# A change to a kernel

A Trainium2 kernel in Tile for eight cores. Each change is traced through the code before it is run; then its result is given, and at the end why.

## The inputs

From the reference program:

~~~python
D_MODEL = 2048
BATCH = 1
SEQ = 256
DEPTH = 1
CHUNK = 64
EPS = 1e-6
MIX_WIDTH = D_MODEL
RET_HEAD_DIM = 128
RET_WIDTH = MIX_WIDTH // 2
RET_HEADS = RET_WIDTH // RET_HEAD_DIM
ROPE_BASE = 10000.0
SWA_HEAD_DIM = 64
SWA_WIDTH = MIX_WIDTH - RET_WIDTH
SWA_HEADS = SWA_WIDTH // SWA_HEAD_DIM
SWA_GQA_RATIO = 8
SWA_KV_HEADS = SWA_HEADS // SWA_GQA_RATIO
SWA_WINDOW = 128
WINDOW_CHUNKS = SWA_WINDOW // CHUNK
RET_COLS = 4 * RET_WIDTH
SWA_Q_COLS = SWA_HEADS * SWA_HEAD_DIM
SWA_KV_COLS = SWA_KV_HEADS * SWA_HEAD_DIM
SWA_COLS = SWA_Q_COLS + 2 * SWA_KV_COLS
IN_COLS = RET_COLS + SWA_COLS
D_FF = ((8 * D_MODEL // 3 + 255) // 256) * 256
CONV_WIDTH = 3
NEG_INF = -1e30
kernel_name = "hybrid_retention_swa_sink_convglu"
_drawn_inputs = setup_float32
def setup_float32(seed: int = 0) -> dict:
    key = jax.random.key(0)
    ks = jax.random.split(key, 13)
    f32 = jnp.float32
    nrm = lambda k, shape: jax.random.normal(k, shape, f32)
    return {
        "x": nrm(ks[0], (BATCH, SEQ, D_MODEL)),
        "ln1": 1.0 + 0.02 * nrm(ks[1], (DEPTH, D_MODEL)),
        "w_in": nrm(ks[2], (DEPTH, D_MODEL, IN_COLS)) * D_MODEL ** -0.5,
        "b_swa": 0.02 * nrm(ks[3], (DEPTH, SWA_COLS)),
        "ret_gn": 1.0 + 0.02 * nrm(ks[4], (DEPTH, RET_WIDTH)),
        "sinks": nrm(ks[5], (DEPTH, SWA_HEADS)),
        "w_out": nrm(ks[6], (DEPTH, MIX_WIDTH, D_MODEL)) * MIX_WIDTH ** -0.5,
        "ln2": 1.0 + 0.02 * nrm(ks[7], (DEPTH, D_MODEL)),
        "w_ffn_in": nrm(ks[8], (DEPTH, D_MODEL, 2 * D_FF)) * D_MODEL ** -0.5,
        "conv_w": nrm(ks[9], (DEPTH, CONV_WIDTH, D_FF)) * CONV_WIDTH ** -0.5,
        "conv_b": 0.02 * nrm(ks[10], (DEPTH, D_FF)),
        "w_ffn_out": nrm(ks[11], (DEPTH, D_FF, D_MODEL)) * D_FF ** -0.5,
        "ln_f": 1.0 + 0.02 * nrm(ks[12], (D_MODEL,)),
    }
def setup_float32(seed=0):
    import zlib
    import numpy as np
    out = dict(_drawn_inputs(seed))
    spreads = {}
    factors = {'ln1': 2.961,
     'b_swa': 12.85,
     'ret_gn': 6.66,
     'sinks': 64.0,
     'ln2': 10.507,
     'conv_b': 14.99,
     'ln_f': 8.467}
    for name, (base, spread) in spreads.items():
        noise = np.random.default_rng([zlib.crc32(name.encode()), seed]).standard_normal(out[name].shape)
        drawn = base * np.exp(spread * noise) if base else spread * noise
        out[name] = __import__('jax').numpy.asarray(drawn.astype(out[name].dtype))
    for name, factor in factors.items():
        out[name] = (out[name] * factor).astype(out[name].dtype)
    return out
def setup_inputs():
    return {k: jnp.asarray(v).astype(jnp.bfloat16) for k, v in setup_float32(0).items()}
~~~

## The kernel

This version passes the check below.

~~~python
import contextlib
import ml_dtypes
import numpy as np
import concourse.bass as bass
from concourse import mybir
from concourse.kernels.custom_comms.operand import DstId, remote_transfer
from concourse.libnrt import PhysicalAddress, get_dma_mask_from_physical, logical_to_physical_core_id
ACT = mybir.ActivationFunctionType
ALU = mybir.AluOpType
AXX = mybir.AxisListType.X
BF = mybir.dt.bfloat16
F32 = mybir.dt.float32
R8 = ("core_a", "core_b", "hbm")
C8 = ("hbm", "core_a", "core_b")
EPS = 1e-6
D = 2048
KT = 16
KI = 8
FS = 704
NB = 6
GROUPS = ((0, 128), (128, 64), (192, 64))
def col_block(r):
    return (r % 2) * 4 + r // 2
def input_shard_spec():
    return {
        "x": (None, None, "hbm"),
        "w_in": (None, "hbm", None),
        "ln1": (None, "hbm"),
        "ret_gn": (None, R8),
        "sinks": (None, R8),
        "w_out": (None, None, C8),
        "ln2": (None, C8),
        "conv_w": (None, None, R8),
        "conv_b": (None, R8),
        "w_ffn_out": (None, None, C8),
        "ln_f": (C8,),
    }
def _tables():
    half = 64
    inv = 10000.0 ** (-np.arange(half, dtype=np.float64) / half)
    ang = np.arange(256, dtype=np.float64)[:, None] * inv[None, :]
    cs = np.stack([np.cos(ang), np.sin(ang)], axis=1)
    cs = cs.reshape(2, 128, 2, 64).transpose(1, 0, 2, 3).reshape(128, 256).astype(np.float32)
    lg = np.log1p(-np.exp2(-5.0 - np.arange(8, dtype=np.float64)))
    i = np.arange(128)
    dist = np.abs(i[:, None] - i[None, :])
    ok = (i[:, None] // 64) <= (i[None, :] // 64)
    sc = 128.0 ** -0.5
    diag = np.exp(lg[:, None, None] * dist) * ok * sc
    off = np.exp(lg[:, None, None] * (128 + i[None, None, :] - i[None, :, None])) * sc
    dec = np.concatenate([off, diag], axis=2).astype(np.float32)
    dec = dec.reshape(8 * 128, 256)
    ident = np.eye(128, dtype=np.float32)
    im = np.zeros((2, 772), np.float32)
    im[0, :64] = 1
    im[1, 64:128] = 1
    NEG = -1e30
    m0 = im[:, 128:386].reshape(2, 2, 129)
    m1 = im[:, 386:772].reshape(2, 2, 193)
    m0[0, :, 64:128] = NEG
    m1[0, :, 128:192] = NEG
    m1[1, :, 0:64] = NEG
    return cs, dec, ident, im
def kernel(tc, ins, outs):
    nc = tc.nc
    cs_np, dec_np, id_np, im_np = _tables()
    bf = lambda a: a.astype(ml_dtypes.bfloat16)
    tf_d = nc.inline_tensor(np.concatenate([cs_np, id_np], axis=1), name="tf_tab")
    id_d = nc.inline_tensor(bf(id_np), name="id_tab")
    dec_d = nc.inline_tensor(bf(dec_np), name="dec_tab")
    im_d = nc.inline_tensor(bf(im_np), name="im_tab")
    x = ins["x"]
    w_in = ins["w_in"]
    POOL = mybir.EngineType.Pool
    SYNC = mybir.DependencyInfo(mybir.DependencyClass.Sync, mybir.DependencyReason.DATA)
    with contextlib.ExitStack() as es:
        es.enter_context(tc.manual_schedule(engines={mybir.EngineType.PE, mybir.EngineType.SP, POOL, mybir.EngineType.DVE, mybir.EngineType.Activation}))
        pid_e = nc.tensor.partition_id()
        wp = es.enter_context(tc.sbuf_pool(name="weights", bufs=1))
        cp = es.enter_context(tc.sbuf_pool(name="consts", bufs=1))
        sp = es.enter_context(tc.sbuf_pool(name="acts", bufs=1))
        tp = es.enter_context(tc.sbuf_pool(name="tmp", bufs=2))
        pp = es.enter_context(tc.psum_pool(name="ps", bufs=1))
        def bank(i, shape, dt, name):
            return pp.tile(shape, dt, tag=f"bank{i}", name=name)
        xn = [sp.tile([128, 1024], BF, name=f"xn{h}") for h in range(2)]
        idb_t = cp.tile([128, 128], BF, name="idb")
        idb = idb_t[:]
        vec = cp.tile([8, 128], BF, name="vec")
        nc.sync.dma_start(out=xn[0][:], in_=x[0, 0:128, :])
        nc.scalar.dma_start(out=idb, in_=id_d[:, :])
        nc.sync.dma_start(out=xn[1][:], in_=x[0, 128:256, :])
        nc.scalar.dma_start(out=vec[:], in_=ins["ln1"][0, :].rearrange("(k p) -> k p", p=128))
        pid_sp = nc.sync.partition_id()
        win = wp.tile([128, KI, 6, 256], BF, tag="big", name="win")
        pair = pid_sp // 2
        w_ret = w_in[0, :, 0:4096].rearrange("(k p) (g m c) -> k p g m c", p=128, m=4, c=256)
        w_q = w_in[0, :, 4096:5120].rearrange("(k p) (m c) -> p k m c", p=128, c=256)
        w_kv = w_in[0, :, 5120:5376].rearrange("(k p) c -> p k c", p=128)
        def load_ret(k):
            return win[:, k, 0:4, :], w_ret[k, :, :, bass.ds(pair, 1), :].rearrange("p g m c -> p (g m) c")
        for k0, n in ((0, 2), (2, 2), (4, 4)):
            (nc.sync if k0 else nc.scalar).dma_start(out=win[:, k0 : k0 + n, 5, :], in_=w_kv[:, k0 : k0 + n, :])
            nc.sync.dma_start(out=win[:, k0 : k0 + n, 4, :], in_=w_q[:, k0 : k0 + n, bass.ds(pair, 1), :].rearrange("p k m c -> p (k m) c"))
        for k in range(5):
            dst, src = load_ret(k)
            nc.sync.dma_start(out=dst, in_=src)
        bsr = cp.tile([1, 256], BF, name="bsr")
        im = cp.tile([128, 772], BF, name="im")
        nc.gpsimd.memset(im[:], 0.0)
        snk = cp.tile([2, 2], BF, name="snk")
        gnr = cp.tile([1, 128], BF, name="gnr")
        def small_loads():
            pid = nc.scalar.partition_id()
            nc.scalar.dma_start(out=bsr[:, 0:128], in_=ins["b_swa"][0:1, bass.ds(pid * 128, 128)])
            kvb = ins["b_swa"][0:1, 1024:1280].rearrange("o (a c) -> o a c", a=2)
            nc.scalar.dma_start(out=bsr[:, 128:256].rearrange("p (a c) -> p a c", a=2), in_=kvb[:, :, bass.ds((pid // 4) * 64, 64)])
            nc.scalar.dma_start(out=im[0:2, :], in_=im_d[:, :])
            nc.scalar.dma_start(out=snk[:], in_=ins["sinks"][0, :].partition_broadcast(2))
            nc.scalar.dma_start(out=gnr[:], in_=ins["ret_gn"][0:1, :])
        queue = []
        def later(dst, src):
            queue.append((dst, src))
        gate = []
        def issue(n):
            for dst, src in queue[:n]:
                d = nc.sync.dma_start(out=dst, in_=src)
                for g in gate:
                    tc.add_manual_dep(d.ins, g.ins.name, SYNC, reason="load after an exchange")
                gate.clear()
            del queue[:n]
        for k in range(5, KI):
            later(*load_ret(k))
        tf = cp.tile([128, 384], F32, name="tf")
        later(tf[:], tf_d[:, :])
        cs = tf[:, 0:256].rearrange("p (h a c) -> p h a c", h=2, a=2)
        idf = tf[:, 256:384]
        dec_t = cp.tile([128, 256], BF, name="dec")
        dec = dec_t[:]
        later(dec, dec_d[bass.ds(pid_sp * 128, 128), :])
        masks = [im[:, 128:386].rearrange("p (a b) -> p a b", a=2), im[:, 386:772].rearrange("p (a b) -> p a b", a=2)]
        wo = wp.tile([128, KT, 256], BF, name="wo")
        wout = [(wo[:, k0 : k0 + 4, :], ins["w_out"][0, 128 * k0 : 128 * k0 + 512, :].rearrange("(k p) c -> p k c", p=128)) for k0 in range(0, 16, 4)]
        for q in (2, 3, 0, 1):
            later(*wout[q])
        n_tables = len(queue) - 2
        cvw = cp.tile([4, FS], BF, name="cvw")
        l2r = cp.tile([2, 128], BF, name="l2r")
        lnf = cp.tile([128, 256], BF, name="lnf")
        small = [
            (cvw[0:3, :], ins["conv_w"][0, :, :]),
            (cvw[3:4, :], ins["conv_b"][0:1, :]),
            (l2r[:], ins["ln2"][0, :].rearrange("(k p) -> k p", p=128)),
            None,
            None,
            (lnf[:], ins["ln_f"][:].partition_broadcast(128)),
        ]
        wf = wp.tile([128, KT, 2, FS], BF, name="wf")
        for c0, c1, n in ((0, 384, 2), (384, 704, 4)):
            for k0 in range(0, 16, n):
                for ab in range(2):
                    src = ins["w_ffn_in"][0, 128 * k0 : 128 * (k0 + n), bass.ds(pid_sp * FS + (5632 * ab + c0), c1 - c0)]
                    later(wf[:, k0 : k0 + n, ab, c0:c1], src.rearrange("(k p) c -> p k c", p=128))
        first = queue[n_tables + 2 :]
        del queue[n_tables + 2 :]
        queue.extend(d or first.pop(0) for d in small)
        queue.extend(first)
        wz = cp.tile([128, 512], BF, name="wz")
        nc.vector.memset(wz[:], 0.0)
        def warm(ps, n):
            for _ in range(n):
                nc.tensor.matmul(ps, lhsT=wz[:, 0:128], rhs=wz[:, 0 : ps.shape[1]], start=True, stop=True)
        warm(bank(5, [128, 512], F32, "warm0")[:], 4)
        vt0 = cp.tile([128, 8], F32, name="vt0")
        def rsqrt_into(out, ms):
            return nc.gpsimd.tensor_tensor(out=out, in0=ms, in1=nhalf[:, 0 : ms.shape[1]], op=ALU.pow)
        ssqr = sp.tile([128, 2], F32, name="ssqr")
        precs = sp.tile([128, 2, 256], BF, name="precs")
        prec = [sp.tile([128, 512], BF, name=f"prec{h}") for h in range(2)]
        mixs = sp.tile([128, 2, 128], BF, name="mixs")
        mixr = [sp.tile([128, 128], BF, name=f"mixr{h}") for h in range(2)]
        mixs_all = sp.tile([128, 8, 2, 128], BF, name="mixs_all")
        mixr_all = [sp.tile([128, 8, 128], BF, name=f"mixr_all{h}") for h in range(2)]
        hall = [sp.tile([128, 8, 2, 128], BF, name=f"hall{h}") for h in range(2)]
        sqall = [sp.tile([128, 8], F32, name=f"sqall{h}") for h in range(2)]
        gall = [[sp.tile([128, 8, 2, 128], BF, name=f"gall{h}{i}") for i in range(3)] for h in range(2)]
        fin = [sp.tile([128, 8, 256], BF, name=f"fin{h}") for h in range(2)]
        finq = [sp.tile([128, 24], F32, name=f"finq{h}") for h in range(2)]
        shared = [ssqr, precs, *prec, mixs_all, *mixr_all, *hall, *sqall, *gall[0], *gall[1], *fin, *finq]
        cc = es.enter_context(tc.collective(replica_groups=[list(range(8))], shared_outs=[t[:] for t in shared], sems=19))
        def core_of(arm, rank):
            node = arm.logical - arm.logical % 8
            pa = PhysicalAddress.from_phys(logical_to_physical_core_id(node + rank, 0, trn_type="TRN2"))
            return pa, get_dma_mask_from_physical(arm.pa.phys, pa.phys)
        def to_partner(*sends):
            for arm in tc.SwitchCoreId([POOL], n=128):
                pa, mask = core_of(arm, arm.logical % 8 ^ 1)
                nq = bin(mask).count("1")
                for dst, src, sem in sends:
                    cc.remote_dma_fused(
                        [remote_transfer(dst_ids=[DstId(rid=pa.rid, pnc=pa.pnc)], dma_engine_mask=mask, remote_sem=cc.sems[sem].sem, src=src, dst=dst)]
                    )
            for dst, src, sem in sends:
                cc.wait_inc(cc.sems[sem], nq, acquire=[dst])
        def allgather(dst, src, sem):
            n = cc.remote_dma_broadcast_einops(dst, src, remote_sem=cc.sems[sem], repeat="R p f -> S p R f")
            cc.wait_inc(cc.sems[sem], n, acquire=[dst])
        ssq = sp.tile([128, 2], F32, name="ssq")
        xT = []
        for h in range(2):
            junk = tp.tile([128, 1024], BF, tag="junk", bufs=1, name=f"junk{h}")
            nc.scalar.activation(junk[:], xn[h][:], ACT.Square, accum_out=ssq[:, h : h + 1])
            t = sp.tile([128, KI, 128], BF, name=f"xT{h}")
            for q in range(0, KI, 4):
                ps = bank((7, 6, 5, 7)[2 * h + q // 4], [128, 4, 128], BF, f"xtp{h}{q}")
                for k in range(q, q + 4):
                    nc.tensor.transpose(ps[:, k - q, :], xn[h][:, 128 * k : 128 * k + 128], idb)
                if h == 0 and q == 0:
                    vps = bank(2, [128, 8], BF, "vps")
                    nc.tensor.transpose(vps[:], vec[:], idb[0:8, 0:8])
                    nc.vector.tensor_copy(vt0[:], vps[:])
                nc.vector.tensor_tensor(out=t[:, q : q + 4], in0=ps[:], in1=vt0[:, q : q + 4].unsqueeze(2).to_broadcast([128, 4, 128]), op=ALU.mult)
            xT.append(t)
        small_loads()
        to_partner((ssqr[:], ssq[:], 12))
        ones_r = cp.tile([1, 128], BF, name="ones_r")
        nc.vector.memset(ones_r[:], 1.0)
        ones_b = cp.tile([128, 1], BF, name="ones_b")
        nc.vector.memset(ones_b[:], 1.0)
        ones_f = cp.tile([128, 128], F32, name="ones_f")
        nc.vector.memset(ones_f[:], 1.0)
        nidb = cp.tile([128, 128], BF, name="nidb")
        nc.vector.tensor_scalar(out=nidb[:], in0=idb, scalar1=-1.0, scalar2=None, op0=ALU.mult)
        nhalf = cp.tile([128, 2], F32, name="nhalf")
        nc.vector.memset(nhalf[:], -0.5)
        rs1, rs1e, rs1h = [], [], []
        def row_scales():
            ss1 = sp.tile([128, 2], F32, name="ss1")
            nc.vector.tensor_tensor(out=ss1[:], in0=ssq[:], in1=ssqr[:], op=ALU.add)
            ms1 = sp.tile([128, 2], F32, name="ms1")
            nc.vector.tensor_scalar(out=ms1[:], in0=ss1[:], scalar1=1.0 / D, scalar2=EPS, op0=ALU.mult, op1=ALU.add)
            rsq1 = sp.tile([128, 2], F32, name="rsq1")
            rsqrt_into(rsq1[:], ms1[:])
            rsq1h = sp.tile([128, 2], F32, name="rsq1h")
            nc.vector.tensor_scalar(out=rsq1h[:], in0=rsq1[:], scalar1=0.5, scalar2=None, op0=ALU.mult)
            rs1[:] = [rsq1[:, h : h + 1] for h in range(2)]
            rsq1e = sp.tile([128, 2], F32, name="rsq1e")
            nc.vector.tensor_scalar(out=rsq1e[:], in0=rsq1[:], scalar1=0.125, scalar2=None, op0=ALU.mult)
            rs1e[:] = [rsq1e[:, h : h + 1] for h in range(2)]
            rs1h[:] = [rsq1h[:, h : h + 1] for h in range(2)]
        csr = []
        def rope_table(h):
            c = sp.tile([128, 2, 64], F32, name=f"csr{h}")
            nc.vector.tensor_scalar(out=c[:], in0=cs[:, h], scalar1=rs1[h], scalar2=None, op0=ALU.mult)
            csr.append(c)
        own = (pid_e % 2) * 128
        oth = 128 - own
        kvc = (pid_e // 4) * 64
        P1, P2, PO = [], [], []
        for h in range(2):
            PO.append(bank(3 * h, [128, 4, 128], F32, f"PO_{h}"))
            P2.append(bank(3 * h + 1, [128, 512], F32, f"P2_{h}"))
            P1.append(bank(3 * h + 2, [128, 4, 128], F32, f"P1_{h}"))
        def project_swa(h, k):
            lt, sk = xT[h][:, k, :], dict(skip_group_check=True)
            nc.tensor.matmul(P2[h][:, 256:384], lhsT=lt, rhs=win[:, k, 4, bass.ds(oth, 128)], start=k == 0, stop=k == KI - 1, **sk)
            kv = win[:, k, 5, :].rearrange("p (a c) -> p a c", a=2)
            nc.tensor.matmul(P2[h][:, 128:256], lhsT=lt, rhs=kv[:, :, bass.ds(kvc, 64)], start=False, stop=False, **sk)
            nc.tensor.matmul(P2[h][:, 0:128], lhsT=lt, rhs=win[:, k, 4, bass.ds(own, 128)], start=False, stop=False, **sk)
        def project(h, k):
            nc.tensor.matmul(PO[h][:], lhsT=xT[h][:, k, :], rhs=win[:, k, 0:4, bass.ds(oth, 128)], start=k == 0, stop=k == KI - 1)
        def project_own(h, k):
            nc.tensor.matmul(P1[h][:], lhsT=xT[h][:, k, :], rhs=win[:, k, 0:4, bass.ds(own, 128)], start=k == 0, stop=False, skip_group_check=True)
        psend = []
        bsw = cp.tile([128, 256], BF, name="bsw")
        def send_swa():
            t = sp.tile([128, 2, 256], BF, name="psends")
            gate.append(nc.scalar.copy(t[:, 0, :], P2[0][:, 128:384]))
            gate.append(nc.vector.tensor_copy(t[:, 1, :], P2[1][:, 128:384]))
            to_partner((precs[:], t[:], 17))
        def send(h):
            t = sp.tile([128, 512], BF, name=f"psend{h}")
            src = PO[h][:].rearrange("p g c -> p (g c)")
            gate.append(nc.vector.tensor_copy(t[:], src) if h else nc.scalar.copy(t[:], src))
            psend.append(t)
            if h:
                to_partner(*((prec[i][:], psend[i][:], 13 + i) for i in range(2)))
        def bias_rows():
            bp = bank(7, [128, 256], F32, "bp")
            nc.tensor.matmul(bp[:], lhsT=ones_r[:], rhs=bsr[:], start=True, stop=True)
            nc.vector.tensor_scalar(out=bsw[:, 0:128], in0=bp[:, 0:128], scalar1=0.125, scalar2=None, op0=ALU.mult)
            nc.vector.tensor_copy(bsw[:, 128:256], bp[:, 128:256])
            for h in range(2):
                nc.vector.tensor_copy(masks[h][0:2, :, 128 + 64 * h], snk[:])
        def accumulate_swa(h):
            sk = dict(skip_group_check=True)
            nc.tensor.matmul(P2[h][:, 0:128], lhsT=idb, rhs=precs[:, h, 128:256], start=False, stop=False, **sk)
            nc.tensor.matmul(P2[h][:, 128:256], lhsT=idb, rhs=precs[:, h, 0:128], start=False, stop=True, **sk)
        def accumulate_ret(h):
            nc.tensor.matmul(P1[h][:].rearrange("p g c -> p (g c)"), lhsT=idb, rhs=prec[h][:, 0:512], start=False, stop=True, skip_group_check=True)
        gnc = cp.tile([128, 1], F32, name="gnc")
        vN, kT_r, kT_s, sw = [], [], [], []
        p_sb = [sp.tile([128, 2, 130 + 128 * h], BF, name=f"p_sb{h}") for h in range(2)]
        nc.vector.memset(p_sb[1][:], 0.0)
        qzs = [sp.tile([128, 2, 128], BF, name=f"qz{h}") for h in range(2)]
        for h in range(2):
            nc.vector.memset(qzs[h][:], 0.0)
        gates, tanhs, values = [], [], []
        def retention(h):
            P = P1[h][:].rearrange("p g c -> p (g c)")
            qk = P[:, 0:256].rearrange("p (a b c) -> p (a b) c", a=2, b=2)
            A = tp.tile([128, 2, 2, 64], BF, tag="rA", name=f"rA{h}")
            B = tp.tile([128, 2, 2, 64], BF, tag="rB", name=f"rB{h}")
            f4 = lambda t: t[:].rearrange("p a b c -> p (a b) c")
            v = sp.tile([128, 128], BF, name=f"vN{h}")
            values.append(lambda: nc.scalar.activation(v[:], P[:, 256:384], ACT.Copy, scale=rs1[h]))
            vN.append(v)
            th = tp.tile([128, 128], F32, tag="th", name=f"th{h}")
            tg = tp.tile([128, 128], F32, tag="tg", name=f"tg{h}")
            def tanh_gate():
                nc.scalar.activation(th[:], P[:, 384:512], ACT.Tanh, scale=rs1h[h])
                nc.gpsimd.tensor_scalar(out=tg[:], in0=th[:], scalar1=1.0, scalar2=rs1h[h], op0=ALU.add, op1=ALU.mult)
            tanhs.append(tanh_gate)
            nc.vector.tensor_tensor(out=f4(A), in0=qk, in1=csr[h][:, 0, :].unsqueeze(1).to_broadcast([128, 4, 64]), op=ALU.mult)
            yield "1"
            nc.vector.tensor_tensor(out=f4(B), in0=qk, in1=csr[h][:, 1, :].unsqueeze(1).to_broadcast([128, 4, 64]), op=ALU.mult)
            yield "1b"
            tps = bank((0, 3)[h], [128, 2, 128], F32, f"rtp{h}")
            sk = dict(skip_group_check=True)
            for a in range(2):
                nc.tensor.matmul(tps[:, a, :], lhsT=A[:, a].rearrange("p b c -> p (b c)"), rhs=idb, start=a == 0, stop=False, **sk)
            for a in range(2):
                nc.tensor.matmul(tps[64:128, a, :], lhsT=B[:, a, 0, :], rhs=idb, start=False, stop=a == 1, **sk)
                nc.tensor.matmul(tps[0:64, a, :], lhsT=B[:, a, 1, :], rhs=nidb[:], start=False, stop=a == 1, **sk)
            qkT = sp.tile([128, 2, 128], BF, name=f"qkT{h}")
            nc.scalar.copy(qkT[:], tps[:])
            kT_r.append(qkT)
            yield "3"
            sg = tp.tile([128, 128], F32, tag="sg", name=f"sg{h}")
            gates.append(lambda: nc.vector.tensor_tensor(out=sg[:], in0=P[:, 384:512], in1=tg[:], op=ALU.mult))
            sps = bank((7, 2)[h], [128, 2, 128], F32, f"rs{h}")
            for s in range(h + 1):
                j = s + 1 - h
                nc.tensor.matmul(sps[:, j, :], lhsT=kT_r[s][:, 1, :], rhs=qkT[:, 0, :], start=True, stop=True)
            yield "5"
            pt = tp.tile([128, 2, 128], BF, tag="rpt", name=f"rpt{h}")
            j0 = 1 - h
            nc.vector.tensor_tensor(out=pt[:, j0:, :], in0=sps[:, j0:, :], in1=dec.rearrange("p (a b) -> p a b", a=2)[:, j0:, :], op=ALU.mult)
            yield "6"
            ops = bank((6, 3)[h], [128, 128], F32, f"ro{h}")
            for s in range(h + 1):
                nc.tensor.matmul(ops[:], lhsT=pt[:, s + 1 - h, :], rhs=vN[s][:], start=s == 0, stop=s == h)
            yield "7"
            st = tp.tile([128, 6], F32, tag="bnst", name=f"bnst{h}")
            nc.vector.bn_stats(st[:], ops[:])
            yield "8"
            mv = tp.tile([128, 2], F32, tag="bnmv", name=f"bnmv{h}")
            nc.vector.bn_aggr(mv[:], st[:])
            ve = tp.tile([128, 1], F32, tag="bnve", name=f"bnve{h}")
            nc.gpsimd.tensor_scalar(out=ve[:], in0=mv[:, 1:2], scalar1=EPS, scalar2=None, op0=ALU.add)
            rg = tp.tile([128, 1], F32, tag="bnrg", name=f"bnrg{h}")
            rsqrt_into(rg[:], ve[:])
            yield "8b"
            oc = tp.tile([128, 128], F32, tag="oc", name=f"oc{h}")
            nc.vector.scalar_tensor_tensor(out=oc[:], in0=ops[:], scalar=mv[:, 0:1], in1=sg[:], op0=ALU.subtract, op1=ALU.mult)
            yield "9"
            ro = tp.tile([128, 128], BF, tag="ro", name=f"rout{h}")
            nc.scalar.activation(ro[:], oc[:], ACT.Copy, scale=rg[:])
            yield "10"
            tp2 = bank((7, 2)[h], [128, 128], BF, f"rot2{h}")
            nc.tensor.transpose(tp2[:], ro[:], idb)
            gate.append(nc.vector.tensor_tensor(out=mixr[h][:], in0=tp2[:], in1=gnc[:].to_broadcast([128, 128]), op=ALU.mult))
            yield "11"
        def swa(h):
            P = P2[h]
            s = sp.tile([128, 5, 64], BF, name=f"sw{h}")
            sv = s[:].rearrange("p a b -> p (a b)")
            nc.vector.scalar_tensor_tensor(out=sv[:, 192:320], in0=P[:, 128:256], scalar=rs1[h], in1=bsw[:, 128:256], op0=ALU.mult, op1=ALU.add)
            nc.vector.scalar_tensor_tensor(out=sv[:, 0:128], in0=P[:, 0:128], scalar=rs1e[h], in1=bsw[:, 0:128], op0=ALU.mult, op1=ALU.add)
            nc.vector.tensor_copy(sv[:, 128:192], sv[:, 192:256])
            sw.append(s)
            yield "1"
            tps = bank((6, 7)[h], [128, 2, 128], BF, f"stp{h}")
            nc.tensor.transpose(tps[:, 0, :], sv[:, 0:128], idb)
            tk = tps[:, 1, :]
            nc.tensor.transpose(tk, sv[:, 128:256], idb)
            yield "2"
            kk = sp.tile([128, 128], BF, name=f"skT{h}")
            nc.scalar.copy(kk[:], tk)
            kT_s.append(kk)
            qz = qzs[h]
            nc.scalar.copy(qz[0:64, 0, :], tps[0:64, 0, :])
            nc.scalar.copy(qz[64:128, 1, :], tps[64:128, 0, :])
            yield "3"
            nk = 128 + 64 * h
            sps = bank((1, 4)[h], [128, 2, 256], F32, f"ss{h}")
            for hd in range(2):
                nc.tensor.matmul(sps[:, hd, 0 : nk + 1], lhsT=im[:, 0:128], rhs=masks[h][:, hd, :], start=True, stop=False, skip_group_check=True)
                if h:
                    nc.tensor.matmul(sps[:, hd, 0:64], lhsT=qz[:, hd, :], rhs=kT_s[0][:, 64:128], start=False, stop=False, skip_group_check=True)
                nc.tensor.matmul(sps[:, hd, nk - 128 : nk], lhsT=qz[:, hd, :], rhs=kk[:], start=False, stop=True, skip_group_check=True)
            yield "4"
            nm = tp.tile([128, 2], F32, tag="nm", name=f"nm{h}")
            nc.vector.reduce_max(nm[:], sps[:, :, 0 : nk + 1], axis=AXX, negate=True)
            yield "5"
            den = tp.tile([128, 2], F32, tag="den", name=f"den{h}")
            p = p_sb[h]
            for hd in range(2):
                nc.scalar.activation(p[:, hd, 64 * h : 64 * h + nk + 1], sps[:, hd, 0 : nk + 1], ACT.Exp, bias=nm[:, hd : hd + 1], accum_out=den[:, hd : hd + 1])
            yield "6"
            nb = h + 1
            pps = bank((7, 6)[h], [128, 2, nb, 128], BF, f"ppt{h}")
            pT = tp.tile([128, 2, nb, 128], BF, tag="pT", name=f"pT{h}")
            for hd in range(2):
                for b in range(nb):
                    nc.tensor.transpose(pps[:, hd, b, :], p[:, hd, 128 * b : 128 * b + 128], idb)
            yield "7"
            rd = tp.tile([128, 2], F32, tag="rd", name=f"rd{h}")
            nc.vector.reciprocal(rd[:], den[:])
            nc.vector.tensor_copy(pT[:], pps[:])
            yield "8"
            ops = bank((1, 4)[h], [128, 2, 64], F32, f"so{h}")
            for hd in range(2):
                for b in range(nb):
                    nc.tensor.matmul(ops[:, hd, :], lhsT=pT[:, hd, b, :], rhs=sw[b + h + 1 - nb][:, 4, :], start=b == 0, stop=b == nb - 1)
            yield "9"
            so = tp.tile([128, 2, 64], BF, tag="so", name=f"sout{h}")
            nc.vector.tensor_tensor(out=so[:], in0=ops[:], in1=rd[:].unsqueeze(2).to_broadcast([128, 2, 64]), op=ALU.mult)
            yield "10"
            tp2 = bank((7, 6)[h], [128, 128], BF, f"sot{h}")
            nc.tensor.transpose(tp2[:], so[:].rearrange("p a b -> p (a b)"), idb)
            gate.append(nc.scalar.copy(mixs[:, h, :], tp2[:]))
            yield "11"
        def mix_exchange(h):
            if h:
                nc.scalar.activation(gel[:], wz[:, 0:1], ACT.Gelu)
            allgather(mixr_all[h][:], mixr[h][:], h)
        gel = cp.tile([128, 1], F32, name="gel")
        xcol = (pid_e // 2) * 256
        x1l = [sp.tile([128, 2, 128], BF, name=f"x1l{h}") for h in range(2)]
        x1b = [sp.tile([128, 2, 128], BF, name=f"x1b{h}") for h in range(2)]
        x1n = [sp.tile([128, 256], BF, name=f"x1n{h}") for h in range(2)]
        op = []
        for h in range(2):
            op.append(None)
        def out_proj_swa(h, cb):
            if not cb:
                op[h] = [bank(b, [128, 128], F32, f"op{h}{b}") for b in ((0, 4), (1, 5))[h]]
            ps = op[h][cb]
            nc.tensor.matmul(ps[:], lhsT=xn[h][:, bass.ds(xcol + 128 * cb, 128)], rhs=idb, start=True, stop=False)
            for r in range(8):
                nc.tensor.matmul(ps[:], lhsT=wo[:, 8 + r, 128 * cb : 128 * cb + 128], rhs=mixs_all[:, r, h, :], start=False, stop=False)
        def out_proj_part(h, q):
            cb = q // 4
            for r in range(2 * (q % 4), 2 * (q % 4) + 2):
                nc.tensor.matmul(op[h][cb][:], lhsT=wo[:, r, 128 * cb : 128 * cb + 128], rhs=mixr_all[h][:, r, :], start=False, stop=r == 7)
        def out_proj(h):
            if h:
                for q in range(8):
                    out_proj_part(1, q)
                x1_stats(0, sq0)
            ps = op[h]
            for cb in range(2):
                last = nc.vector.tensor_tensor(out=x1l[h][:, cb, :], in0=ps[cb][:], in1=vt[:, cb : cb + 1].to_broadcast([128, 128]), op=ALU.mult)
            gate.append(last)
            allgather(hall[h][:].rearrange("p r a b -> p r (a b)"), x1l[h][:].rearrange("p a b -> p (a b)"), 2 + h)
            sq = tp.tile([128, 2, 128], BF, tag="x1sq", name=f"x1sq{h}")
            for cb in range(2):
                nc.scalar.activation(sq[:, cb, :], ps[cb][:], ACT.Square)
            for cb in range(2):
                nc.vector.tensor_copy(x1b[h][:, cb, :], ps[cb][:])
            return sq
        def x1_stats(h, sq):
            qs = bank((6, 0)[h], [128, 1], F32, f"qs{h}")
            for cb in range(2):
                nc.tensor.matmul(qs[:], lhsT=sq[:, cb, :], rhs=ones_b[:], start=cb == 0, stop=cb == 1)
            qf = tp.tile([128, 1], F32, tag="qf", name=f"qf{h}")
            gate.append(nc.vector.tensor_copy(qf[:], qs[:]))
            n = cc.remote_dma_broadcast_einops(sqall[h][:].unsqueeze(2), qf[:], remote_sem=cc.sems[4 + h], repeat="R p f -> S p R f")
            cc.wait_inc(cc.sems[4 + h], n, acquire=[sqall[h][:]])
        def x1_natural(h):
            xt = bank((6, 0)[h], [128, 2, 128], BF, f"x1t{h}")
            for cb in range(2):
                nc.tensor.transpose(xt[:, cb, :], x1b[h][:, cb, :], idb)
            nc.vector.tensor_copy(x1n[h][:], xt[:].rearrange("p a b -> p (a b)"))
        vt = cp.tile([128, 26], F32, name="vt")
        nc.vector.memset(vt[:], 0.0)
        def gain_column():
            gp = bank(6, [128, 1], BF, "gp")
            nc.tensor.transpose(gp[:], gnr[:], idb[0:1, 0:1])
            nc.scalar.copy(gnc[:], gp[:])
        def channel_columns():
            vp2 = bank(7, [128, 26], BF, "vp2")
            nc.tensor.transpose(vp2[:, 0:2], l2r[:], idb[0:2, 0:2])
            for b in range(NB):
                w = 128 if b < 5 else 64
                nc.tensor.transpose(vp2[0:w, 2 + 4 * b : 6 + 4 * b], cvw[:, 128 * b : 128 * b + w], idb[0:4, 0:4])
            nc.scalar.copy(vt[:, 0:22], vp2[:, 0:22])
            nc.scalar.copy(vt[0:64, 22:26], vp2[0:64, 22:26])
        chains = dict(r=retention(0), s=swa(0), R=retention(1), S=swa(1))
        order = (
            "W1 c0 c1 W1 c2 c3 W1 d0 d1 d2 d3 W1 c4 c5 c6 c7 d4 d5 d6 d7 sendS a0 b0 a1 b1 z a2 b2 k n a3 b3 a4 b4 +s *s s1 S1 p0 p1 a5 b5 s2 s3 a6 b6 S2 S3 p2 a7 send0 b7 send1 p3 p4 s4 s5 s6 p5 p6 S4 S5 S6 "
            "p7 q0 s7 s8 ++ r1 r1b x u q1 s9 s10 q2 S7 S8 q3 r3 s11 q4 S9 S10 q5 r5 r6 S11 q6 m r7 q7 ** r8 R1 g r8b X U w4x6 R1b r9 r10 w4x4 R3 r11 0 w6x4 R5 R6 G y0 y1 R7 R8 R8b v y2 y3 w6x4 R9 R10 w6x4 R11 1 "
            "A B C D E F I H o"
        )
        warms = {}
        for step in order.split():
            k = int(step[-1]) if step[-1].isdigit() else -1
            if step[0] == "w":
                i, n = map(int, step[1:].split("x"))
                if i not in warms:
                    warms[i] = bank(i, [128, 128], F32, f"warm{i}")
                warm(warms[i][:], n)
            elif step[0] == "W":
                warm(P1[1][:].rearrange("p g c -> p (g c)"), k)
            elif step == "send0":
                send(0)
            elif step == "send1":
                send(1)
                issue(2 + 4 + 3)
                rope_table(0)
                rope_table(1)
            elif step == "sendS":
                send_swa()
                issue(n_tables)
            elif step == "k":
                bias_rows()
            elif step == "z":
                row_scales()
            elif step == "m":
                allgather(mixs_all[:].rearrange("p r a b -> p r (a b)"), mixs[:].rearrange("p a b -> p (a b)"), 18)
                issue(3)
            elif step[0] == "y":
                out_proj_swa(k // 2, k % 2)
            elif step[0] in "cd":
                project_swa("cd".index(step[0]), k)
            elif step[0] in "ab":
                project("ab".index(step[0]), k)
            elif step[0] in "pq":
                project_own("pq".index(step[0]), k)
            elif step[0] in "+*":
                (accumulate_swa if step[1] == "s" else accumulate_ret)("+*".index(step[0]))
            elif step in "01":
                mix_exchange(int(step))
                issue(3 - 3 * int(step))
            elif step in "xX":
                values["xX".index(step)]()
            elif step in "uU":
                tanhs["uU".index(step)]()
            elif step in "gG":
                gates["gG".index(step)]()
            elif step == "n":
                gain_column()
            elif step == "v":
                channel_columns()
            elif step == "o":
                sq0 = out_proj(0)
                issue(10)
            elif step in "ABCDEFIH":
                out_proj_part(0, "ABCDEFIH".index(step))
            else:
                assert next(chains[step[0]]) == step[1:], step
        wu = wp.tile([128, 8, 5, 256], BF, tag="big", name="wu")
        wuh = wp.tile([128, 4, 256], BF, name="wuh")
        for b in range(5):
            src = ins["w_ffn_out"][0, :, :].rearrange("(r f) c -> f r c", f=FS)
            later(wu[:, :, b, :], src[128 * b : 128 * b + 128])
        for q in range(2):
            src = ins["w_ffn_out"][0, :, :].rearrange("(m q f) c -> q f m c", q=2, f=FS)
            later(wuh[64 * q : 64 * q + 64], src[q, 640:704])
        sq1 = out_proj(1)
        for h in range(2):
            nc.vector.memset(fin[h][:], 0.0)
            nc.vector.memset(finq[h][:], 0.0)
        wl = wp.tile([128, KT, 2, 64], BF, name="wl")
        rs2b, dgs = [], []
        def norm2(h):
            ss = tp.tile([128, 1], F32, tag="ss2", name=f"ss2{h}")
            nc.vector.reduce_sum(ss[:], sqall[h][:], axis=AXX)
            ms = tp.tile([128, 1], F32, tag="ms2", name=f"ms2{h}")
            nc.vector.tensor_scalar(out=ms[:], in0=ss[:], scalar1=1.0 / D, scalar2=EPS, op0=ALU.mult, op1=ALU.add)
            r = tp.tile([128, 1], F32, tag="r2", name=f"r2{h}")
            rsqrt_into(r[:], ms[:])
            dg = tp.tile([128, 128], F32, tag="dg", name=f"dg{h}")
            nc.vector.tensor_scalar(out=dg[:], in0=idf, scalar1=r[:], scalar2=None, op0=ALU.mult)
            dgs.append(dg)
        def norm2_rows(h):
            ps = bank((6, 0)[h], [128, 128], F32, f"rsb{h}")
            nc.tensor.matmul(ps[:], lhsT=ones_f[:], rhs=dgs[h][:], start=True, stop=True)
            b = sp.tile([128, 128], F32, name=f"rs2b{h}")
            nc.vector.tensor_copy(b[:], ps[:])
            rs2b.append(b)
        gT = [sp.tile([128, NB, 128], BF, name=f"gT{h}") for h in range(2)]
        aS = [sp.tile([128, NB, 130], BF, name=f"aS{h}") for h in range(2)]
        nc.vector.memset(aS[0][:, :, 0:2], 0.0)
        for h in range(2):
            nc.vector.memset(gT[h][64:128, 5, :], 0.0)
        slots = sorted((2 * col_block(r) + j, r, j) for r in range(8) for j in range(2))
        unit = [0]
        def ffn_in(h, b):
            w = 128 if b < 5 else 64
            ps = bank(2 + unit[0] % 4, [128, 2, 128], F32, f"u{h}{b}")
            unit[0] += 1
            if b < 5:
                for ab in range(2):
                    for i, (k, r, j) in enumerate(slots):
                        nc.tensor.matmul(ps[:, ab, :], lhsT=wf[:, k, ab, 128 * b : 128 * b + 128], rhs=hall[h][:, r, j, :], start=i == 0, stop=i == KT - 1)
                pa, pbb = ps[:, 0, :], ps[:, 1, :]
            else:
                for i, (k, r, j) in enumerate(slots):
                    nc.tensor.matmul(ps[:, 0, :], lhsT=wl[:, k].rearrange("p a c -> p (a c)"), rhs=hall[h][:, r, j, :], start=i == 0, stop=i == KT - 1)
                pa, pbb = ps[0:64, 0, :], ps[64:128, 0, :]
            return ps, pa, pbb
        def ffn_in_first(n):
            tiles = [bank(2 + b, [128, 2, 128], F32, f"u0{b}") for b in range(n)]
            unit[0] += n
            for i, (k, r, j) in enumerate(slots):
                if i == KT // 2:
                    x1_stats(1, sq1)
                    issue(len(queue))
                for b in range(n):
                    for ab in range(2):
                        nc.tensor.matmul(
                            tiles[b][:, ab, :], lhsT=wf[:, k, ab, 128 * b : 128 * b + 128], rhs=hall[0][:, r, j, :],
                            start=i == 0 and ab == 0, stop=i == KT - 1, skip_group_check=True,
                        )
            return [(0, b, t, t[:, 0, :], t[:, 1, :]) for b, t in enumerate(tiles)]
        def ffn_gate(h, b, ps, pa, pbb):
            w = 128 if b < 5 else 64
            a = aS[h]
            bs = tp.tile([128, 128], BF, tag="bs", bufs=4, name=f"bs{h}{b}")
            y = tp.tile([128, 128], F32, tag="cy", bufs=3, name=f"cy{h}{b}")
            y1 = tp.tile([128, 128], F32, tag="cy1", bufs=3, name=f"cy1{h}{b}")
            y2 = tp.tile([128, 128], F32, tag="cy2", bufs=3, name=f"cy2{h}{b}")
            ge = tp.tile([128, 128], BF, tag="ge", bufs=4, name=f"ge{h}{b}")
            cw = lambda j: vt[0:w, 2 + 4 * b + j : 3 + 4 * b + j]
            nc.vector.tensor_tensor(out=a[0:w, b, 2:130], in0=pa, in1=rs2b[h][0:w, :], op=ALU.mult)
            if h:
                nc.scalar.copy(a[0:w, b, 0:2], aS[0][0:w, b, 128:130])
            nc.scalar.activation(y[0:w, :], a[0:w, b, 0:128], ACT.Identity, scale=cw(0), bias=cw(3))
            nc.vector.tensor_tensor(out=bs[0:w, :], in0=pbb, in1=rs2b[h][0:w, :] if b < 5 else rs2b[h][64:128, :], op=ALU.mult)
            def taps():
                nc.vector.scalar_tensor_tensor(out=y1[0:w, :], in0=a[0:w, b, 1:129], scalar=cw(1), in1=y[0:w, :], op0=ALU.mult, op1=ALU.add)
                nc.vector.scalar_tensor_tensor(out=y2[0:w, :], in0=a[0:w, b, 2:130], scalar=cw(2), in1=y1[0:w, :], op0=ALU.mult, op1=ALU.add)
                nc.scalar.activation(ge[0:w, :], y2[0:w, :], ACT.Gelu)
            def product():
                nc.vector.tensor_tensor(out=gT[h][0:w, b, :], in0=ge[0:w, :], in1=bs[0:w, :], op=ALU.mult)
                if b % 2:
                    i = b // 2
                    allgather(gall[h][i][:].rearrange("p r a b -> p r (a b)"), gT[h][:, b - 1 : b + 1, :].rearrange("p a b -> p (a b)"), [6, 7, 8][i] + 3 * h)
            advance()
            pending.append([taps, product])
        pending = []
        def advance():
            for stages in pending[::-1]:
                stages.pop(0)()
            pending[:] = [p for p in pending if p]
        gh = [sp.tile([128, 4, 128], BF, name=f"gh{h}") for h in range(2)]
        def ffn_out(h):
            g5 = gall[h][2][0:64, :, 1, :].rearrange("p (m q) t -> p m q t", q=2)
            nc.vector.tensor_copy(gh[h][0:64], g5[:, :, 0, :])
            nc.vector.tensor_copy(gh[h][64:128], g5[:, :, 1, :])
            ps = [bank(((7, 6, 2), (1, 0, 3))[h][c], [128, w], F32, f"y{h}{c}") for c, (_, w) in enumerate(GROUPS)]
            cs_ = [slice(c0, c0 + w) for c0, w in GROUPS]
            for c in range(3):
                nc.tensor.matmul(ps[c][:], lhsT=idb, rhs=x1n[h][:, cs_[c]], start=True, stop=False)
            for b in range(4):
                for r in range(8):
                    for c in range(3):
                        nc.tensor.matmul(ps[c][:], lhsT=gall[h][b // 2][:, r, b % 2, :], rhs=wu[:, r, b, cs_[c]], start=False, stop=False)
            for c in range(3):
                for r in range(8):
                    nc.tensor.matmul(ps[c][:], lhsT=gall[h][2][:, r, 0, :], rhs=wu[:, r, 4, cs_[c]], start=False, stop=False)
                for m in range(4):
                    nc.tensor.matmul(ps[c][:], lhsT=gh[h][:, m, :], rhs=wuh[:, m, cs_[c]], start=False, stop=m == 3)
            return ps
        def fin_incs():
            total = 0
            for r in range(8):
                src_pa, dst_pa = (PhysicalAddress.from_phys(logical_to_physical_core_id(q, 0, trn_type="TRN2")) for q in (r, 0))
                total += bin(get_dma_mask_from_physical(src_pa.phys, dst_pa.phys)).count("1")
            return 2 * total
        def ffn_send(h, ps):
            z = sp.tile([128, 256], BF, name=f"z{h}")
            zs = sp.tile([128, 3], F32, name=f"zs{h}")
            jk = tp.tile([128, 256], BF, tag="jk", name=f"jk{h}")
            for c, (c0, w) in enumerate(GROUPS):
                cols = slice(c0, c0 + w)
                last = nc.vector.tensor_tensor(out=z[:, cols], in0=ps[c][:], in1=lnf[:, cols], op=ALU.mult)
                nc.scalar.activation(jk[:, cols], ps[c][:], ACT.Square, accum_out=zs[:, c : c + 1])
            for arm in tc.SwitchCoreId([POOL], n=128):
                me = arm.logical % 8
                pa, mask = core_of(arm, 0)
                sem = cc.sems[15 + h].sem
                for src, dst in ((z[:], fin[h][:, col_block(me), :]), (zs[:], finq[h][:, 3 * me : 3 * me + 3])):
                    cc.remote_dma_fused([remote_transfer(dst_ids=[DstId(rid=pa.rid, pnc=pa.pnc)], dma_engine_mask=mask, remote_sem=sem, src=src, dst=dst)])
                if not me:
                    cc.wait_inc(cc.sems[15 + h], fin_incs(), acquire=[fin[h][:], finq[h][:]])
            return last
        def final(h):
            zj = tp.tile([128, 24], F32, tag="zj", name=f"zj{h}")
            zm = tp.tile([128, 1], F32, tag="zm", name=f"zm{h}")
            nc.vector.tensor_tensor_reduce(out=zj[:], in0=finq[h][:], in1=ones_f[:, 0:24], scale=1.0 / D, scalar=EPS, op0=ALU.mult, op1=ALU.add, accum_out=zm[:])
            zr = tp.tile([128, 1], F32, tag="zr", name=f"zr{h}")
            rsqrt_into(zr[:], zm[:])
            yo = sp.tile([128, D], BF, name=f"yo{h}")
            f = fin[h][:].rearrange("p r c -> p (r c)")
            nc.scalar.activation(yo[:, 1536:2048], f[:, 1536:2048], ACT.Copy, scale=zr[:])
            nc.vector.tensor_scalar(out=yo[:, 0:512], in0=f[:, 0:512], scalar1=zr[:], scalar2=None, op0=ALU.mult)
            nc.vector.tensor_scalar(out=yo[:, 512:1536], in0=f[:, 512:1536], scalar1=zr[:], scalar2=None, op0=ALU.mult)
            return yo
        def store(h, yo):
            rows = outs[0][0, 128 * h : 128 * h + 128, :]
            a = [eng.dma_start(out=rows[:, c0:c1], in_=yo[:, c0:c1]) for eng, c0, c1 in ((nc.sync, 0, 512), (nc.scalar, 1536, 2048), (nc.sync, 512, 1536))]
            return a
        done = ffn_in_first(3)
        norm2(0)
        norm2(1)
        norm2_rows(0)
        for i, (h, b) in enumerate([(1, 0), (1, 1), (1, 2), (0, 3), (0, 4), (0, 5), (1, 3), (1, 4), (1, 5)]):
            if i == 3:
                nc.gpsimd.tensor_copy(wl[:], wf[:, :, :, 640:704])
            done.append((h, b, *ffn_in(h, b)))
            if i == 2:
                x1_natural(0)
                x1_natural(1)
            n = 3 if i == 0 else 1
            for _ in range(n):
                ffn_gate(*done.pop(0))
            if i == 0:
                norm2_rows(1)
        while done:
            ffn_gate(*done.pop(0))
        while pending:
            advance()
        y0 = ffn_out(0)
        y1 = ffn_out(1)
        ffn_send(0, y0)
        yo0 = final(0)
        last = ffn_send(1, y1)
        d0 = store(0, yo0)
        for d in d0:
            tc.add_manual_dep(d.ins, last.ins.name, SYNC, reason="after the last exchange is ready")
        store(1, final(1))
~~~

## The check

Each version is built for the chip and then run in the instruction-level simulator with its race detector on. The run must end, and the outputs must be finite and agree with the reference within bounds. A version can fail by a data race, a semaphore race, a deadlock, NaN or inf, wrong values, a read of memory that it has not written, or a refusal by the build. The simulator fills memory that was never written with NaN and refuses most reads of bytes that still belong to an earlier tile. Tile gives a tile its slot at its first write; tiles of one tag take their slots in the order in which the code first writes them, while other ready work may be reordered; a deadlock over slots is found when the kernel is built. The race detector takes semaphore waits and drains, with what follows from them, as order. Queue order serves between TensorE's matmuls and transposes, except in the row-tile case below; on another engine it does not order a compute instruction's write after an earlier compute instruction's read, whatever the distance. It also counts as data races, when nothing orders them, two engines on one PSUM bank and 32-partition quadrant, reads included; two matmuls from different row tiles of one tiling mode into one bank and quadrant; and two Pool instructions in which different Q7 cores both read or both write the same 16 partitions, the cores being counted from each operand's start partition. A wait on an engine's compute instruction covers its earlier compute instructions. Most reads of SBUF or PSUM bytes last written under another tensor's name are refused, padding included.

## Change 1, to the kernel above

~~~diff
--- before.py
+++ after.py
@@ -102,7 +102,7 @@
         for k0, n in ((0, 2), (2, 2), (4, 4)):
             (nc.sync if k0 else nc.scalar).dma_start(out=win[:, k0 : k0 + n, 5, :], in_=w_kv[:, k0 : k0 + n, :])
             nc.sync.dma_start(out=win[:, k0 : k0 + n, 4, :], in_=w_q[:, k0 : k0 + n, bass.ds(pair, 1), :].rearrange("p k m c -> p (k m) c"))
-        for k in range(5):
+        for k in range(6):
             dst, src = load_ret(k)
             nc.sync.dma_start(out=dst, in_=src)
         bsr = cp.tile([1, 256], BF, name="bsr")
@@ -129,7 +129,7 @@
                     tc.add_manual_dep(d.ins, g.ins.name, SYNC, reason="load after an exchange")
                 gate.clear()
             del queue[:n]
-        for k in range(5, KI):
+        for k in range(6, KI):
             later(*load_ret(k))
         tf = cp.tile([128, 384], F32, name="tf")
         later(tf[:], tf_d[:, :])
@@ -409,7 +409,7 @@
                 nc.scalar.activation(p[:, hd, 64 * h : 64 * h + nk + 1], sps[:, hd, 0 : nk + 1], ACT.Exp, bias=nm[:, hd : hd + 1], accum_out=den[:, hd : hd + 1])
             yield "6"
             nb = h + 1
-            pps = bank((7, 6)[h], [128, 2, nb, 128], BF, f"ppt{h}")
+            pps = bank((7, 1)[h], [128, 2, nb, 128], BF, f"ppt{h}")
             pT = tp.tile([128, 2, nb, 128], BF, tag="pT", name=f"pT{h}")
             for hd in range(2):
                 for b in range(nb):
@@ -427,7 +427,7 @@
             so = tp.tile([128, 2, 64], BF, tag="so", name=f"sout{h}")
             nc.vector.tensor_tensor(out=so[:], in0=ops[:], in1=rd[:].unsqueeze(2).to_broadcast([128, 2, 64]), op=ALU.mult)
             yield "10"
-            tp2 = bank((7, 6)[h], [128, 128], BF, f"sot{h}")
+            tp2 = bank((7, 1)[h], [128, 128], BF, f"sot{h}")
             nc.tensor.transpose(tp2[:], so[:].rearrange("p a b -> p (a b)"), idb)
             gate.append(nc.scalar.copy(mixs[:, h, :], tp2[:]))
             yield "11"
@@ -499,8 +499,8 @@
             nc.scalar.copy(vt[0:64, 22:26], vp2[0:64, 22:26])
         chains = dict(r=retention(0), s=swa(0), R=retention(1), S=swa(1))
         order = (
-            "W1 c0 c1 W1 c2 c3 W1 d0 d1 d2 d3 W1 c4 c5 c6 c7 d4 d5 d6 d7 sendS a0 b0 a1 b1 z a2 b2 k n a3 b3 a4 b4 +s *s s1 S1 p0 p1 a5 b5 s2 s3 a6 b6 S2 S3 p2 a7 send0 b7 send1 p3 p4 s4 s5 s6 p5 p6 S4 S5 S6 "
-            "p7 q0 s7 s8 ++ r1 r1b x u q1 s9 s10 q2 S7 S8 q3 r3 s11 q4 S9 S10 q5 r5 r6 S11 q6 m r7 q7 ** r8 R1 g r8b X U w4x6 R1b r9 r10 w4x4 R3 r11 0 w6x4 R5 R6 G y0 y1 R7 R8 R8b v y2 y3 w6x4 R9 R10 w6x4 R11 1 "
+            "c0 c1 c2 c3 d0 d1 d2 d3 c4 c5 c6 c7 d4 d5 d6 d7 sendS a0 b0 a1 b1 z a2 b2 k n a3 b3 a4 b4 p0 +s *s s1 S1 a5 b5 p1 a6 b6 s2 s3 S2 S3 p2 a7 send0 b7 send1 p3 p4 s4 s5 s6 p5 p6 S4 S5 S6 "
+            "p7 q0 s7 s8 ++ r1 r1b x u q1 s9 s10 q2 q3 r3 s11 q4 q5 r5 r6 q6 r7 q7 ** r8 R1 g r8b S7 S8 X U S9 R1b S10 r9 r10 R3 S11 m r11 0 w6x4 R5 R6 G w6x4 R7 R8 R8b v y0 y1 y2 y3 R9 R10 w6x4 R11 1 "
             "A B C D E F I H o"
         )
         warms = {}
~~~

### Trace

1. The hunks, in order.
   - `range(6)`: the load of `win[:, 5, 0:4, :]` is issued at once on SP.
   - `range(6, KI)`: `queue` starts with two loads instead of three.
   - `ppt1` moves from tag bank6 to bank1.
   - `sot1` moves from bank6 to bank1.
   - `order`: the four W1 steps go, `w4x6` and `w4x4` go, the w6 steps thin out, and p0, p1, q3 to q7, S7 to S11, m, v and y0 to y3 move.

2. Do the load counts still fit? `queue` holds k=6, k=7, tf, dec and four wout pieces, so 8 entries, and `n_tables = len(queue) - 2` gives 6. `issue(n_tables)` at sendS sends ret6, ret7, tf, dec, wout[2], wout[3]. Left over are wout[0] and wout[1], and `first = queue[n_tables + 2 :]` starts at index 8, the first wf load, as intended. `issue(2 + 4 + 3)` then meets the same entries as before. tf is written before `rope_table` reads it, and wo rows 8 to 15 before y0.

3. Does load k=5 lose a needed wait? Only the `gate` dependency goes. It ordered the load after the copies of sendS, and those touch `psends`, not `win`. The slice is first written by this DMA and first read at a5, so Tile's RAW wait covers it.

4. Do the chain assertions hold? `next(chains[step[0]]) == step[1:]` needs each chain in sequence. s reads 1 to 11. S reads 1, 2, 3, 4, 5, 6, then 7, 8, 9, 10, 11. r reads 1, 1b, 3, 5, 6, 7, 8, 8b, 9, 10, 11, and R the same. a, b, p and q each run 0 to 7; `+s` precedes s1, `*s` precedes S1, `++` follows p7 and `**` follows q7. The list indices exist too: g follows r3, X and U follow R1, G follows R3.

5. Bank 1, walked by first write: P2_0 (c0), ss0 (s4), so0 (s9), ppt1 (S7), sot1 (S11), then op11 of half 1 (y2), and later y10. Last reads: P2_0 at sendS and s1; ss0 at s6; so0 at s10; ppt1 at S8 by `nc.vector.tensor_copy(pT[:], pps[:])`; sot1 at S11 by the ACT copy into mixs. Each is traced before the next tile's first write: s10 precedes S7, and S11 precedes y2. `ppt1` is 2·2·128 bf16, 1024 bytes, within one 2 KiB bank. No slot cycle arises here.

6. Bank 6 now runs gp (n), stp0 (s2), ro0 (r7), warm6 (first w6, after step 0), then qs0. stp0 is read in s3; ro0 is read in r8 and r9, both before w6. The warm tile has no reader and no other tile of the tag comes between its uses.

7. Bank 4 without warm4: P2_1, ss1 (read S6), so1 (S9, read S10), op04 at y1. Bank 5: warm0, xtp10, P1_1, op15 at y3. The readers of P1_1 are R1, R1b, X, U and G, all before y3. Bank 0: rtp0 is read in r3, before y0. Bank 2: vps, P1_0 at p0, then rs1 at R5; its last reader, g, is earlier.

8. Did the W steps initialise P1_1? They were start=True writes of zeros that nothing read. `project_own(1, 0)` has `start=k == 0` over all 512 columns. The Trainium skill's PSUM page says `first_mm` clears the bits of the whole bank on the written quadrants and overwrites, so q0 begins the sum cleanly.

9. Bank 7: bp, stp1 (S2, read S3), ppt0 (s7, read s8), sot0 (s11), rs0 (r5, read r6), rot20 (r11), vp2 (v). The K=4 and K=2 transposes of vp2 come after rot20, which DVE reads into mixr[0]; all their operands start at partition 0, so no second row tile is involved.

10. Could m now deadlock? It follows S11, which writes `mixs[:, 1]`, and uses semaphore 18; step 0 uses semaphore 0. Every core issues the same Pool sequence, and S11's inputs (sw, p_sb, so1) come earlier in program order with none waiting on `mixs_all`. y0 reads `mixs_all` after `acquire=[dst]`. `issue(3)` at m waits only on copies already traced.

11. Tagged tmp tiles (rA, th, tg, sg, pT, den, so) have two buffers and two uses each, so moved steps compete for no slot. Pool operands all start at partition 0, so the Q7 core mapping is unchanged.

12. No fault was found. The riskiest new access is the write of ppt1 over so0 in bank 1; s10's DVE read, `nc.vector.tensor_tensor(out=so[:], in0=ops[:]`, is traced before S7 and Tile orders the reuse. The forecast is a pass.

Verdict before the run: it passes the check (chance of passing: 92 in 100).

### Result

The version passed the check.

## Why change 1 passed

A near version deadlocked:

~~~text
concourse.bass_interp.DeadlockException: Deadlock detected!
Tile ppt1_1008 (needed by I-1010, InstMatmult from kernel.py::416) is waiting for a slot of tag 'bank6' of pool 'ps' (bufs=1); all of that tag's slots are held by ro0_989.
If the tiles on a line above must be live at the same time, raise bufs= for their tag or give some of them another tag.
Core 0, ins I-1011, InstMatmult from kernel.py::416 deadlocked waiting for instruction I-1010, InstMatmult from kernel.py::416 to start in instruction I-1011
Core 0, ins I-1012, InstMatmult from kernel.py::416 deadlocked waiting for instruction I-1011, InstMatmult from kernel.py::416 to start in instruction I-1012
[cut]
~~~

From that version to this one:

~~~diff
--- before.py
+++ after.py
@@ -410,5 +410,5 @@
             yield "6"
             nb = h + 1
-            pps = bank((7, 6)[h], [128, 2, nb, 128], BF, f"ppt{h}")
+            pps = bank((7, 1)[h], [128, 2, nb, 128], BF, f"ppt{h}")
             pT = tp.tile([128, 2, nb, 128], BF, tag="pT", name=f"pT{h}")
             for hd in range(2):
@@ -428,5 +428,5 @@
             nc.vector.tensor_tensor(out=so[:], in0=ops[:], in1=rd[:].unsqueeze(2).to_broadcast([128, 2, 64]), op=ALU.mult)
             yield "10"
-            tp2 = bank((7, 6)[h], [128, 128], BF, f"sot{h}")
+            tp2 = bank((7, 1)[h], [128, 128], BF, f"sot{h}")
             nc.tensor.transpose(tp2[:], so[:].rearrange("p a b -> p (a b)"), idb)
             gate.append(nc.scalar.copy(mixs[:, h, :], tp2[:]))
~~~

The risky spot is the moved step S7. In the new order, `r7` writes `ro0` into bank 6, and its last reader is step r9, the DVE op with `in0=ops[:]` that writes `oc`. S7 and S8 now stand between them: `r7 q7 ** r8 R1 g r8b S7 S8 X U S9 R1b S10 r9`.

With `ppt1` still in bank 6, the transposes of S7 wait for `ro0`'s slot. The DVE copy of S8, `nc.vector.tensor_copy(pT[:], pps[:])`, waits for those transposes, and r9 stands behind it in DVE's order. This is the near version's message: `ppt1_1008` waits for tag `'bank6'`, "held by ro0_989". The message names the tile pair; the part through DVE is read from the code.

`bank((7, 1)[h], ...)` puts `ppt1` in bank 1 instead. There the earlier tile is `so0`, last read at s10, which the order places well before S7, so nothing behind S7 is needed to free the slot.

In the kernel before the change, `ppt1` also used bank 6. Its order protected it: S7 to S11 all came before r7.

The deciding rule, one slot per tag until its tile is released, comes from `bufs=1` and the message. The build finds this cycle, so the near version yields no program.

On a chip. No chip run of this version is shown, and a pass in the simulator leaves that open.

The trace in hindsight. The forecast was right. Step 5 decided it: `so0` is read at s10, before S7, so bank 1 is free for `ppt1`. Step 6 set down `ro0`'s life from r7 to r9 but did not connect it with why `ppt1` had to leave bank 6.

False, step 1: "the w6 steps thin out". There are three `w6x4` before and three after; one moved from after y3 to after G. Its list of moved steps is also inexact: it leaves out s2 and s3, which now follow a6 and b6, and it names v, which still comes right after R8b.

Step 4's "g follows r3" and "G follows R3" do not establish that the list entries exist. `gates.append` stands after `yield "3"`, so it runs in r5 and R5. The order places g and G after those, so the conclusion holds.

The result settles the trace's slot and count checks for the simulator.

To carry over. When steps are moved across another chain that shares a one-slot PSUM tag, find the last reader of the tile then holding the slot and check that it does not stand, on any engine, behind work that waits for the new tile.
